# A change to a kernel

A Trainium2 kernel in raw Bass. Each change is traced through the code before it is run; then its result is given, and at the end why.

## The inputs

From the reference program:

~~~python
D_MODEL = 1024
BATCH = 1
SEQ = 256
DEPTH = 2
GRID_W = 64
QBLOCK = 128
NORM_EPS = 1e-6
ROPE_THETA = 10000.0
NEG_INF = -1e30
MLA_HEADS = 8
MLA_Q_RANK = 384
MLA_KV_RANK = 256
MLA_NOPE = 64
MLA_ROPE = 32
MLA_V = 64
DIL_PAIRS = ((128, 1), (512, 4), (2048, 16))
DIL_HALF = 64
DIL_SLOTS = 4
DIL_GROUPS = len(DIL_PAIRS)
DIL_HEADS = DIL_SLOTS * DIL_GROUPS
DIL_HEAD_DIM = 64
GQA_HEADS = 16
GQA_KV_HEADS = 4
GQA_HEAD_DIM = 64
FFN_HIDDEN = -(-8 * D_MODEL // (3 * 256)) * 256
IN_A = MLA_Q_RANK + MLA_KV_RANK + MLA_ROPE
IN_B = 3 * DIL_HEADS * DIL_HEAD_DIM
MIX_IN = IN_A + IN_B
MIX_OUT = MLA_HEADS * MLA_V + DIL_SLOTS * DIL_HEAD_DIM
N_EVEN = (DEPTH + 1) // 2
N_ODD = DEPTH // 2
D_FF = 2816
FFN_RES_WEIGHT = 0.5
GM_WIDTH = 512
GM_GROUPS = 4
GM_CHUNK = 128
RET_HEADS = 4
RET_DK = 64
RET_DV = 128
RET_CHUNK = 128
NSA_HEADS = 8
NSA_KV = 2
NSA_REP = NSA_HEADS // NSA_KV
NSA_DH = 64
CMP_LEN = 32
CMP_STRIDE = 16
CMP_HIDDEN = 128
SLC_BLOCK = 64
N_SELECT = 16
WINDOW = 512
def setup_inputs(seed=0):
    out = dict(first_inputs(seed))
    for name, value in second_inputs(seed + 1).items():
        if name != "x":
            out[name + "_2"] = value
    return out
def setup_inputs(seed=0):
    import zlib
    import numpy as np
    out = dict(_drawn_inputs(seed))
    spreads = {}
    factors = {'mla_q_norm': 8.0,
     'mla_kv_norm': 5.252,
     'mix_norm_c': 5.724,
     'gqa_q_norm': 8.0,
     'gqa_k_norm': 8.0}
    for name, (base, spread) in spreads.items():
        noise = np.random.default_rng([zlib.crc32(name.encode()), seed]).standard_normal(out[name].shape)
        drawn = base * np.exp(spread * noise) if base else spread * noise
        out[name] = __import__('jax').numpy.asarray(drawn.astype(out[name].dtype))
    for name, factor in factors.items():
        out[name] = (out[name] * factor).astype(out[name].dtype)
    return out
~~~

## The kernel

This version passes the check below. Parts that the changes do not touch are left out, as marked.

~~~python
from contextlib import ExitStack
import concourse.bass as bass
import numpy as np
from concourse import mybir
F32 = mybir.dt.float32
F32R = mybir.dt.float32r
ALU = mybir.AluOpType
ACT = mybir.ActivationFunctionType
AX_X = mybir.AxisListType.X
P = 128
S = 256
D = 1024
# ... lines 13 to 18 left out
RQ, RKV = 384, 256
DG, DS = 3, 4
# ... lines 21 to 34 left out
class Plan:
    def __init__(self):
        self.tile, self.step, self.act, self.dve, self.tb = {}, {}, {}, {}, {}
        self.row, self.side, self.end = {}, {}, {}
        self.rows = self.sides = self.ends = 0
        self.tiles = 0
# ... lines 41 to 46 left out
    def more(self, drains, steps_per_tile=1):
        for i, who in enumerate(drains):
# ... lines 49 to 53 left out
    def led_by_pair(self, name, drains, more, pairs=1):
        self.row[name], self.side[name] = self.rows, self.sides
# ... lines 56 to 59 left out
        self.row[name] = self.rows
# ... lines 61 to 72 left out
        self.tb[name] = len(self.copies)
# ... lines 74 to 81 left out
PLAN1.weights("ukv", "AAAA", 4)
PLAN1.batches("dil", "ADADADAA")
PLAN1.batches("mqk", "AAADAAAD")
# ... lines 85 to 92 left out
PLAN1.batches("gqa", "ADADADAAAAAAAAAD")
# ... lines 94 to 103 left out
PLAN2.more(WIN_DRAINS[14:], 2)
PLAN2.batches("cmp", "AA")
PLAN2.pairs("gates", "D" * 12)
PLAN2.batches("ya", "BB")
PLAN2.batches("nsa", "ADADADADADAD")
PLAN2.batches("y", "BB")
PLAN2.weights("branch", "D" * 12, 2)
PLAN2.batches("mix", "BBBB")
PLAN2.product("wo", 4)
PLAN2.batches("n6", "BBBB")
PLAN2.ffn("fb")
TILES = PLAN1.tiles + LAYERS * PLAN2.tiles + 1
SIDES = PLAN1.sides + LAYERS * PLAN2.sides + 1
# ... lines 117 to 123 stand in the diff
def late_copies(name, who):
    return sum(w in (who, "B") for _, w in LATE[:late_no(name) + 1])
class Numbers:
    def __init__(self, l=None):
        self.l = l
        self.plan = PLAN1 if l is None else PLAN2
        p1, p2 = PLAN1, PLAN2
        k = 0 if l is None else l
        def base(a, b):
            return 0 if l is None else a + b * k
        self.tile0_third, self.tile0_slot = divmod(base(p1.tiles, p2.tiles), 3)
        self.step0 = base(len(p1.drains), len(p2.drains))
        self.row0 = base(p1.rows, p2.rows)
# ... lines 137 to 141 left out
        self.tb0_parity = 0 if l is None else len(p1.copies) % 2
# ... lines 143 to 156 left out
    def row(self, stage, pair=0):
# ... lines 158 to 167 left out
        return 3 * self.tile0_third + self.tile0_slot + tile
    def last_step(self, tile):
        if tile < 0:
            return tile
        return self.plan.last_step[tile] if tile < self.plan.tiles else len(self.plan.drains) + tile - self.plan.tiles
    def drained(self, step, who):
        n = "".join(self.plan.drains)[:max(step, 0)].count(who)
        return (self.act0 if who == "A" else self.dve0) + n
    def copied(self, tb, who):
        other = "D" if who == "A" else "A"
        copies = self.plan.copies
        if tb < 0:
            return (self.tb_act0 if who == "A" else self.tb_dve0) + tb
# ... lines 181 to 187 stand in the diff
        return 6 + (self.tb0_parity + tb) % 2 if own is None else own
    def quarters(self, stage):
        order = ((0, 0), (0, 1), (1, 0), (1, 1))
        tb = self.plan.tb[stage]
        return [(tb + j, m, q, self.bank(tb + q) if m == 0 else 2 + q) for j, (m, q) in enumerate(order)]
AG_DIL, AG_MLA, AG_GQA, AG_NSA = 0, 6, 10, 18
CLASSES = 4
def token_order():
    return np.arange(S).reshape(S // CLASSES, CLASSES).T.reshape(-1)
def tables():
    f32 = np.float32
    t = token_order()
    def rope(pos, dim):
# ... lines 201 to 213 left out
    near, far = np.empty((P, 4, M, S), f32), np.empty((P, 8, P), f32)
    for i in range(12):
# ... lines 216 to 219 left out
        if h < 4:
            near[:, i] = halves(table)
        else:
            far[:, i - 4] = table[:P, :P]
    dil = np.concatenate([near.reshape(P, -1), far.reshape(P, -1)], 1)
# ... lines 225 to 246 left out
def build(nc, stream, side, xin, misc, dilb, second, gains, mlag, small, rows, gate_rows, out):
    ctx = ExitStack()
    with ctx:
        base = [16896]
        def gain_no(n):
            return n if type(n) is int and n < 5 else n - 1
        def at(name, off, cols, dt=F32, shape=None):
# ... lines 254 to 297 left out
        near = dbias[:, 0:4 * M * S].rearrange("p (h m k) -> p h m k", h=4, m=M)
        far = dbias[:, 4 * M * S:].rearrange("p (h k) -> p h k", h=8)
# ... lines 300 to 302 left out
        kvTh = at("kvTh", A + 42 * K, 2 * S, F32R, (2, S))
        kvTl = at("kvTl", A + 44 * K, 2 * S, F32R, (2, S))
# ... lines 305 to 320 left out
        og = at("og", A + 18 * K, M * DG * 256, shape=(M, DG, 4, 64))
# ... lines 322 to 347 left out
        def side_of(stage):
            return {"f0": side_opening, "f1": side_first}.get(stage, side_mixer)
# ... lines 350 to 405 left out
        pb = [ctx.enter_context(nc.psum_tensor(f"bank{i}", [P, 512], F32))[:, :] for i in range(8)]
# ... lines 407 to 456 left out
        o_ready = sem("o_ready")
# ... lines 458 to 510 left out
        def rows3(t, kc, w):
            return t[:, 0:kc * w].rearrange("p (k n) -> p k n", k=kc)
        def bank2(i):
            return pb[i].rearrange("p (a n) -> p a n", a=2)
# ... lines 515 to 518 left out
        def mla_groups():
            out = []
            for q in range(2):
                for m in range(M):
                    i = len(out)
                    hs = [4 * q + h for h in range(4)]
                    out.append(dict(
                        q=[mqT[0:DK1, h, m * P:m * P + P] for h in hs], k=[mkT[0:DK1, h, :] for h in hs],
                        v=lambda h, kt, q=q: mkv[:, kt, 4 * q + h, 63:128], vw=65, nk=S, p=P0[i % 2], pt=PT0[i % 2],
                        scale=DK1 ** -0.5, bias=None, out=cat_a[:, m, 256 * q:256 * q + 256].rearrange("p (h d) -> p h d", h=4)))
            return out
        def dil_groups():
            out = []
            for m in range(M):
                for g in range(DG):
# ... lines 534 to 546 stand in the diff
            out = []
            for pair in range(G2 // 2):
                for x_ in range(2):
                    for m in range(M):
                        i = len(out)
                        o = go[:, m, 512 * pair:512 * pair + 512].rearrange("p (h b d) -> p b h d", h=4, b=2)[:, :, 2 * x_:2 * x_ + 2, :]
                        at_ = [(slice(64 * b, 64 * b + 64), 2 * x_ + h) for b in range(2) for h in range(2)]
                        out.append(dict(
                            q=[gqT[r, 4 * pair + h, m * P:m * P + P] for r, h in at_], k=[gkT[r, pair, :] for r, _ in at_],
                            v=lambda s, kt, pair=pair: gv[:, kt, 2 * pair + s // 2, :],
                            vw=65, nk=S, p=P1[i % 2], pt=PT1[i % 2], scale=0.125, bias=None, out=o))
            return out
        def nsa_groups():
            out = []
            for m in range(M):
                for br in range(2):
                    for x_ in range(2):
                        i = len(out)
                        nk_ = P * (m + 1)
                        at_ = [(slice(64 * b, 64 * b + 64), 2 * x_ + h) for b in range(2) for h in range(2)]
                        bias = nbias.rearrange("p (b h) k -> p b h k", b=2)[:, :, 2 * x_:2 * x_ + 2, P * (1 - m):2 * P]
                        out.append(dict(
                            q=[nq[r, h, m * P:m * P + P] for r, h in at_], k=[nk[r, br, 0:nk_] for r, _ in at_],
                            v=lambda s, kt, br=br: nv[:, kt, P * br + 64 * (s // 2):P * br + 64 * (s // 2) + 64], nk=nk_,
                            p=P2[i % 2], pt=PT2[i % 2], scale=1.0, bias=[bias[:, 0], bias[:, 1]],
                            gate=ng[:, m, :, 2 * x_:2 * x_ + 2, 1 + br]))
            return out
        gqa = gqa_groups()
# ... lines 575 to 600 left out
        def _(pool):
# ... lines 602 to 607 left out
            def power(n, src=ms, dst=rstd, e=half, at_=0):
                pool.wait_ge(ms_ready, powers[0] + 1)
                c = slice(at_, at_ + n)
                pool.tensor_tensor(dst[:, c], src[:, c], e[:, c], ALU.pow).then_inc(rstd_ready, 1)
# ... lines 612 to 633 left out
            pool.wait_ge(mx_ready, AG_MLA)
# ... lines 635 to 645 left out
            for s in range(2):
                g4 = ggain[:, 64 * s:64 * s + 64].rearrange("p (a x f) -> p a x f", a=2, x=2)
                for j, angle in enumerate((cos2, sin2, sin2, cos2)):
# ... lines 649 to 740 left out
        def _(pe):
# ... lines 742 to 749 left out
            def bank_free(B, step, first):
                for s, who in ((drain_act, "A"), (drain_dve, "D")):
                    n = B.drained(step if first else step - 1, who)
                    if type(n) is not int or n > 0:
                        pe.wait_ge(s, n)
            def features(B, tile, kc, w, c0, act, o, late=None, chunks=2):
                s = B.slot(tile)
                hi, lo = rows3(whi[s], kc, w), rows3(wlo[s], kc, w)
                for c in range(chunks):
                    for k in range(kc):
                        if late and c == 0 and k == kc // 2:
                            late()
                        cols = slice(c0 + c * P, c0 + c * P + P)
                        last = three(o[:, c, :], (hi[:, k, cols], lo[:, k, cols]), (act[0][:, k, :], act[1][:, k, :]),
                                     k == 0, k == kc - 1)
                return last
            def tokens(B, tile, kc, w, c0, n, act, o, late=None):
                s = B.slot(tile)
                hi, lo = rows3(whi[s], kc, w), rows3(wlo[s], kc, w)
                for m in range(M):
                    for k in range(kc):
# ... lines 771 to 773 left out
                        last = three(o[:, m, 0:n], (act[0][:, k, t], act[1][:, k, t]), (hi[:, k, c0:c0 + n], lo[:, k, c0:c0 + n]),
                                     k == 0, k == kc - 1)
# ... lines 776 to 781 left out
            def bank_used(B, tb):
                n = B.tb0 + tb
                if type(n) is not int or n >= 2:
                    copied(B, tb - 1)
            def batch(B, tb, blocks, rows=P, bank=None, free=False):
                if bank is None and B.own_bank(tb) is None and not free:
                    bank_used(B, tb)
                o = pb[B.bank(tb) if bank is None else bank]
                for i, b in enumerate(blocks):
                    last = pe.transpose(o[0:rows, i * P:i * P + P], b, ident)
                last.then_inc(tb_done, 1)
            def keep_warm(n, bank):
                for _ in range(n):
                    pe.matmul(pb[bank][:, 0:P], ident, ident, start=True, stop=True)
            def turn(B, stage, n, m, q):
                tb, _, _, bank = B.quarters(stage)[2 * m + q]
# ... lines 798 to 800 left out
                batch(B, tb, [y[:, m, (4 * q + k) * P:(4 * q + k + 1) * P] for k in range(4)], bank=bank)
# ... lines 802 to 886 left out
            def dense(B, stage, i, kind, kc=8, w=256, c0=0, n=256, act=(yh, yl), per_tile=1, bank=None, alone=False, late=None, skipped=0, others=False):
                tile, step = B.plan.tile[stage] + i // per_tile - skipped, B.plan.step[stage] + i
                tile_split(B, tile)
                bank_free(B, step, (i == 0 or alone) and not others)
                o = bank2(i % 2 if bank is None else bank)
                if kind == "F":
                    last = features(B, tile, kc, w, c0, act, o, late, n // P)
                else:
                    last = tokens(B, tile, kc, w, c0, n, act, o, late)
                last.then_inc(step_done, 1)
            def ffn(B, stage, f, norm_stage, n, then=None, turn_last=False):
# ... lines 898 to 904 left out
                def up(B, step, bank):
# ... lines 906 to 910 left out
                    for c in range(2):
                        o, cols = bank2(up_banks[bank][c]), slice(c * P, c * P + P)
# ... lines 913 to 964 left out
                    turn(*then, 0, 1)
            def attention(B, stage, groups, ag0, extra=None, needs={}, turned=None, summed=None, ahead_of_values={}):
                first_tb, t = [], B.plan.tb[stage]
                for g in groups:
                    first_tb.append(t)
                    t += g["nk"] // P
                n = len(groups)
                for i in range(n + 2):
                    if i < n:
                        g, a = groups[i], ag0 + i
                        if i in needs:
                            needs[i]()
                        if type(a) is not int or a >= 2:
# ... lines 978 to 983 stand in the diff
                        extra(i)
                    elif i == 1:
                        keep_warm(7, 1)
                    if 1 <= i <= n:
                        g, a, tb = groups[i - 1], ag0 + i - 1, first_tb[i - 1]
                        nt = g["nk"] // P
                        for b in range(nt):
                            hs = range(4) if nt == 1 else (2 * b, 2 * b + 1)
                            pe.wait_ge(p_ready, 2 * a + (2 if nt == 1 else b + 1))
                            batch(B, tb + b, [g["p"][:, h, kt * P:kt * P + P] for h in hs for kt in range(nt)])
                    if i >= 2:
                        g, a, tb = groups[i - 2], ag0 + i - 2, first_tb[i - 2]
                        nt = g["nk"] // P
# ... lines 997 to 1004 left out
                        if type(a) is not int or a >= 1:
                            pe.wait_ge(o_ready, a)
# ... lines 1007 to 1017 left out
            def late_batch(name, blocks):
                if late_no(name):
                    late_copied(LATE[late_no(name) - 1][0])
                for i, b in enumerate(blocks):
                    last = pe.transpose(pb[0][:, i * P:i * P + P], b, ident)
                last.then_inc(late_done, 1)
            def square(B, tb, src, kc, n_blocks, free=False):
                for b in range(n_blocks // 4):
                    batch(B, tb + b, [src(m, 2 * b + k) for k in range(2) for m in range(M)], free=free)
# ... lines 1027 to 1051 left out
                        for k in range(4 * q, 4 * q + 4):
                            if m == 0 and k % 2 == 0:
                                pe.wait_ge(first_lo, k // 2 + 1)
                            last = pe.matmul(pb[0][:, 256 * m:256 * m + 256], yh[:, k, t], lo[:, k, :], start=False, stop=k == 7)
                last.then_inc(step_done, 1)
            opening_step()
            for i in range(1, 9):
                dense(B, "z", i, "T" if i < 3 else "F", n=160 if i == 2 else 256)
            pe.wait_ge(src_ready, 1)
            for m in range(M):
                batch(B, tb + m, [zA[:, m, k * P:k * P + P] for k in range(3)])
            tb_cq, tb_mqk = tb, B.plan.tb["mqk"]
            def queries(i):
# ... lines 1065 to 1071 stand in the diff
            def beside(i):
                if i < 2:
                    dense(B, "z", 9 + i, "T", bank=0, alone=True)
                if i == 0:
                    batch(B, tb_cq + 2, [zA[:, m, RQ + k * P:RQ + k * P + P] for k in range(2) for m in range(M)])
                if i == 2:
                    copied(B, tb_cq + 2)
                    queries(0)
                if i == 3:
                    dense(B, "zv", 0, "T", bank=0, alone=True)
                if i == 4:
                    queries(2)
                if i == 5:
# ... lines 1085 to 1087 left out
                if i == 7:
                    pe.wait_ge(src_ready, 2)
                    head_T(0)
                    head_T(1)
                    pe.wait_ge(drain_act, B.drained(B.plan.step["ukv"] + 4, "A"))
                    pe.wait_ge(kr_spread, 1)
                    head_T(2)
                    head_T(3)
            def behind(i):
                if i == 2:
                    queries(1)
                if i == 4:
                    copied(B, tb_cq + 3)
                    keys_values(0)
                if i == 5:
                    keys_values(2)
            needs = {g: lambda g=g: pe.wait_ge(drain_act, B.drained(B.plan.step["z"] + 7 + g, "A")) for g in range(DG)}
# ... lines 1105 to 1112 stand in the diff
                if i == 4:
                    pe.wait_ge(src_ready, 3)
                    late_batch("cat2", [cat_b[:, m, k * P:k * P + P] for k in range(2) for m in range(M)])
                if i == 5:
                    pe.wait_ge(o_ready, AG_MLA + 2)
                    late_batch("cat0", [cat_a[:, m, k * P:k * P + P] for k in range(2) for m in range(M)])
            pe.wait_ge(one_cols, 1)
            attention(B, "mla", mla_groups(), AG_MLA, between_heads, {0: lambda: copied(B, tb_mqk + 4), 2: lambda: copied(B, tb_mqk + 8)})
            tb = B.plan.tb["ocat"]
            def last_heads():
                pe.wait_ge(o_ready, AG_GQA)
                square(B, tb, lambda m, k: cat_a[:, m, 256 + k * P:256 + k * P + P], 2, 4)
            late_copied("cat2")
# ... lines 1126 to 1135 left out
            def out_blocks(b):
                pe.wait_ge(o_ready, AG_GQA + 2 * b + 2)
# ... lines 1138 to 1143 left out
            def beside(i):
                if i == 1:
                    dense(B, "gqkv", 5, "T", skipped=1)
# ... lines 1147 to 1155 left out
            for i in range(2, 5):
                dense(B, "gqkv", i, "T", skipped=1, late={(1, 0): lambda: batch(B, tb_gqk, head_blocks(0)), (1, 4): lambda: batch(B, tb_gqk + 1, head_blocks(1))} if i == 4 else None)
# ... lines 1158 to 1163 left out
            attention(B, "gqa", gqa, AG_GQA, beside, needs, ahead_of_values={2: third_heads})
# ... lines 1165 to 1168 left out
            def layer(l):
# ... lines 1170 to 1241 left out
                for i in range(2, 14):
                    if i in (4, 8, 10):
                        token_pair(B, "win", i, plan.tile["win"] + i - 1)
                    elif i not in (5, 9, 11):
                        dense(B, "win", i, kinds[i], skipped=1)
# ... lines 1247 to 1264 left out
                def gate_half(h, own=False):
                    p, m = divmod(h, 2)
                    bank_free(B, plan.step["gates"] + h, not own)
# ... lines 1268 to 1310 left out
                attention(B, "nsa", nsa_groups(), AG_NSA + 8 * l, gate_step, summed=values_summed)
# ... lines 1312 to 1354 left out
        def _(act):
            def split(B, tile):
                s = B.slot(tile)
                act.wait_ge(landed[s], B.landed(tile))
                if B.l is not None or tile >= 3:
                    act.wait_ge(step_done, B.step0 + B.last_step(tile - 3) + 1)
                act.activation(whi[s], raw[s], ACT.Copy).then_inc(hi_made, 1)
            def ahead(B, stage, i, per_tile=1):
                if i % per_tile == 0:
                    split(B, B.plan.tile[stage] + i // per_tile + 2)
# ... lines 1365 to 1369 left out
            def hi_T(B, tb, dst, n=512, bank=None):
                act.wait_ge(tb_done, B.tb0 + tb + 1)
                src = pb[B.bank(tb) if bank is None else bank][:, 0:n]
                if len(dst.shape) == 3:
                    src = src.rearrange("p (a n) -> p a n", a=dst.shape[1])
                act.activation(dst, src, ACT.Copy).then_inc(tb_act, 1)
            def plain_T(B, tb, dst, rows_=P):
                if B.plan.copies[tb] == "A":
                    act.wait_ge(tb_done, B.tb0 + tb + 1)
                    act.activation(dst, pb[B.bank(tb)][0:rows_].rearrange("p (a n) -> p a n", a=dst.shape[1]), ACT.Copy).then_inc(tb_act, 1)
            def sumsq(n, parts=range(4)):
                for j in parts:
                    if type(n) is int and n == 0:
# ... lines 1383 to 1386 left out
                    act.activation(y[:, j // 2, c], x[:, j // 2, c], ACT.Square, scale=D ** -0.5,
                                   accum_out=ss[:, j // 2, j % 2:j % 2 + 1]).then_inc(ss_act, 1)
            def hi_norm(B, stage, m, q):
                tb, _, _, bank = B.quarters(stage)[2 * m + q]
                hi_T(B, tb, yh[:, 4 * q:4 * q + 4, m * P:m * P + P], bank=bank)
            def side_split(B, stage):
                hi, src, _ = side_of(stage)
                act.wait_ge(side_in, 16 * (B.side(stage) + 1))
                act.activation(hi, src, ACT.Copy).then_inc(side_hi, 1)
# ... lines 1396 to 1443 left out
            def attention(B, stage, groups, ag0, extra=None, after=None, between=None, copy_leads=(), shared=None):
# ... lines 1445 to 1449 left out
                for i in range(n + 1):
# ... lines 1451 to 1455 left out
                    if i < n:
# ... lines 1457 to 1460 left out
                        if shared is None and g["vw"] == 64 and i >= 4:
                            act.wait_ge(o_ready, a - 3)
                        for h in range(4):
                            src = g["p"][:, h, 0:g["nk"]] if g["bias"] is not None else \
                                pb[2 + 2 * (i % 2) + h // 2][:, (h % 2) * S:(h % 2) * S + S]
                            if g["bias"] is None:
                                ins = act.activation(g["p"][:, h, 0:g["nk"]], src, ACT.Exp, bias=nmx[:, i % 2, h:h + 1], scale=g["scale"])
                            else:
                                d = g["den"][:, h:h + 1] if "den" in g else den[:, i % 4, h:h + 1]
                                ins = act.activation(g["p"][:, h, 0:g["nk"]], src, ACT.Exp, bias=nmx[:, i % 2, h:h + 1],
                                                     scale=g["scale"], accum_out=d)
                            if shared is None and h % 2:
                                ins.then_inc(p_ready, 1)
                        if shared is not None:
# ... lines 1475 to 1477 left out
                    if i < n and shared is not None:
                        act.wait_ge(share_ready, shared + i + 1)
                        for h in range(4):
                            ins = act.activation(g["p"][:, h, 0:g["nk"]], g["p"][:, h, 0:g["nk"]], ACT.Copy, scale=share[:, i % 2, h:h + 1])
# ... lines 1482 to 1490 left out
                    if between:
                        between(i)
# ... lines 1493 to 1506 left out
            for i in range(9):
                ahead(B, "z", i)
                stepped(B, "z", i)
                if i < 3:
                    n = 256 if i < 2 else 160
                    ins = act.activation(zA[:, :, 256 * i:256 * i + n], bank2(i % 2)[:, :, 0:n], ACT.Copy)
                else:
                    ins = act.activation(dqk[:, 2 * i - 6:2 * i - 4, :], bank2(i % 2), ACT.Copy, scale=0.125 if i < 6 else 1.0)
                ins.then_inc(drain_act, 1)
            tb_cq, tb_mqk = B.plan.tb["cq"], B.plan.tb["mqk"]
# ... lines 1517 to 1520 left out
            def values(stage, i, j):
                stepped(B, stage, i)
                act.activation(dv[:, :, 256 * j:256 * j + 256], bank2(0), ACT.Copy).then_inc(drain_act, 1)
            def queries(i):
                stepped(B, "uqa" if i < 2 else "uqb", i % 2)
                act.activation(mq.rearrange("p m h d -> p m (h d)")[:, :, 256 * i:256 * i + 256], bank2(0), ACT.Copy).then_inc(drain_act, 1)
            def keys_values(i):
                stepped(B, "ukv", i)
                kv = bank2(KV_BANKS[i]).rearrange("p m (h d) -> p m h d", h=2)
                act.activation(kasm[:, :, 2 * i:2 * i + 2, 0:64], kv[:, :, :, 0:64], ACT.Copy)
                act.activation(mkv[:, :, 2 * i:2 * i + 2, 64:128], kv[:, :, :, 64:128], ACT.Copy).then_inc(drain_act, 1)
            def group_weights(i):
                if i < 6:
                    split(B, B.plan.tile["uqa"] + i)
                if i == 2:
                    queries(0)
                if i == 4:
                    queries(2)
# ... lines 1539 to 1545 left out
            def projected(i):
                if i < 2:
                    values("z", 9 + i, i)
                if i == 0:
                    hi_T(B, tb_cq + 2, kvTh[:, :, :])
                if i == 2:
                    queries(1)
# ... lines 1553 to 1560 left out
            def head_T(j):
                c = 4 * (j // 4) + 2 * (j % 2)
                plain_T(B, tb_mqk + j, (mqT, mkT)[j // 2 % 2][0:DK1, c:c + 2, :], DK1)
            attention(B, "dil", dil_groups(), AG_DIL, group_weights, projected)
            for j in (0, 1, 2):
                head_T(j)
            def cat_high(name, c):
                act.wait_ge(late_done, late_no(name) + 1)
                act.activation(oTh[:, c:c + 2, :], bank2(0), ACT.Copy).then_inc(late_act, 1)
            def late_heads_T(i):
                if i == 0:
                    for j in (4, 5, 6):
                        head_T(j)
                if i == 4:
                    cat_high("cat2", 0)
            attention(B, "mla", mla_groups(), AG_MLA, late_heads_T, None, lambda i: cat_high("cat0", 2) if i == 4 else None, (3,))
# ... lines 1577 to 1595 left out
            def queries(i, split_ahead=True):
                u = i - 1
                if i < 5 and split_ahead:
                    ahead(B, "gqkv", i - 1)
                stepped(B, "gqkv", i)
                if u >= 2:
                    act.wait_ge(ms_ready, POWERS_GQA + u - 1)
                o = bank2(i % 2)
                act.activation(gsq[u % 2], o, ACT.Square)
                act.activation(gqkv[:, :, 256 * u - 256:256 * u], o, ACT.Copy).then_inc(drain_act, 1)
            for i in range(2, 4):
                queries(i)
            plain_T(B, tb, gkT)
            ahead(B, "gqkv", 3)
# ... lines 1610 to 1615 stand in the diff
                    act.wait_ge(late_done, late_no("heads3") + 1)
                    act.activation(gqT[:, 4:6, :], bank2(0), ACT.Copy).then_inc(late_act, 1)
                if i in outs_turned:
                    outs_high(outs_turned[i])
                if i == 8:
                    ahead(B, "gwo", 0)
# ... lines 1622 to 1628 stand in the diff
            hi_T(B, B.plan.tb["go"], yh[:, 6:8, :])
            ahead(B, "gwo", 2)
            ending(B, 3, "n3")
            ffn(B, "f1", 1, "n3", lambda: side_split(Numbers(0), "fa"))
            def sumsq_scaled(j):
                act.wait_ge(z_ready, j + 1)
                c = slice(512 * (j % 2), 512 * (j % 2) + 512)
                act.activation(zsq[:, j // 2, c], z[:, j // 2, c], ACT.Square, scale=D ** -0.5,
                               accum_out=ss[:, j // 2, 2 + j % 2:3 + j % 2]).then_inc(ss_act, 1)
            def x_scale():
                act.wait_ge(rstd_ready, POWERS_DOUBLE)
                for m in range(M):
                    for q in range(2):
                        c = slice(512 * q, 512 * q + 512)
                        act.activation(xp[:, m, c], z[:, m, c], ACT.Copy, scale=rstd[:, 2 + m:3 + m]).then_inc(x_scaled, 1)
# ... lines 1644 to 1652 left out
            def layer(l):
# ... lines 1654 to 1659 left out
                for i in range(16):
# ... lines 1661 to 1683 left out
                    if i == 14:
                        act.wait_ge(ro_shift, l + 1)
                        for m in range(M):
                            for h in range(HR):
                                j = 4 * m + h
                                ins = act.activation(rnorm[:, m, h * P:h * P + P], pb[4 + m][:, h * P:h * P + P], ACT.Identity,
                                                     bias=ms[:, j:j + 1], scale=rstd[:, j:j + 1])
# ... lines 1691 to 1699 left out
                act.activation(ngf, ngf, ACT.Exp, scale=-1.0).then_inc(ng_exp, 1)
# ... lines 1701 to 1704 left out
                def gate_tanh(h):
# ... lines 1706 to 1708 left out
                    act.activation(g, g, ACT.Tanh, scale=0.5).then_inc(gates_made, 1)
                def compressed_T(m):
                    tb = plan.tb["cmp"] + m
                    act.wait_ge(tb_done, B.tb0 + tb + 1)
                    act.activation(cPT[0:120, m, :], pb[B.bank(tb)][0:120, 0:P], ACT.Copy).then_inc(tb_act, 1)
# ... lines 1714 to 1727 left out
                attention(B, "nsa", nsa_groups(), AG_NSA + 8 * l, beside, lambda i: gate_tanh(2 + i), shared=8 * l)
                ahead(B, "gates", 11)
                gate_tanh(11)
                def mix_high(j):
                    tb, c, m = plan.tb["mix"] + j, j // 2, j % 2
                    act.wait_ge(tb_done, B.tb0 + tb + 1)
                    act.activation(yh[:, 4 * c:4 * c + 4, m * P:m * P + P], pb[B.bank(tb)].rearrange("p (a n) -> p a n", a=4), ACT.Copy,
                                   scale=0.5).then_inc(tb_act, 1)
# ... lines 1736 to 1759 left out
        def _(dve):
# ... lines 1761 to 1781 left out
            def ahead(B, stage, i, per_tile=1):
                if i % per_tile == 0:
                    split(B, B.plan.tile[stage] + i // per_tile + 2)
            def stepped(B, stage, i):
                dve.wait_ge(step_done, B.step0 + B.plan.step[stage] + i + 1)
            def lo_T(B, tb, dst, hi, n=512, bank=None):
                dve.wait_ge(tb_act, B.copied(tb + 1, "A"))
                src = pb[B.bank(tb) if bank is None else bank][:, 0:n]
                if len(dst.shape) == 3:
                    src = src.rearrange("p (a n) -> p a n", a=dst.shape[1])
                dve.tensor_tensor(dst, src, hi.bitcast(F32), ALU.subtract).then_inc(tb_dve, 1)
            def plain_T(B, tb, dst, rows_=P):
                if B.plan.copies[tb] == "D":
                    dve.wait_ge(tb_done, B.tb0 + tb + 1)
                    dve.tensor_copy(dst, pb[B.bank(tb)][0:rows_].rearrange("p (a n) -> p a n", a=dst.shape[1])).then_inc(tb_dve, 1)
# ... lines 1797 to 1818 left out
            def lo_norm(B, stage, m, q):
                tb, _, _, bank = B.quarters(stage)[2 * m + q]
                sl = (slice(None), slice(4 * q, 4 * q + 4), slice(m * P, m * P + P))
                lo_T(B, tb, yl[sl], yh[sl], bank=bank)
            def side_split(B, stage):
                hi, src, lo = side_of(stage)
                dve.wait_ge(side_hi, B.side(stage) + 1)
                dve.tensor_tensor(lo, src, hi.bitcast(F32), ALU.subtract).then_inc(side_lo, 1)
# ... lines 1827 to 1920 left out
            def ffn(B, stage, f, weight, n, norm_stage, then=None, dst=y, beside=None, following=None, classed=False):
# ... lines 1922 to 1925 left out
                def hidden(B, chunks, gates_made, i, j, step, first=False):
                    if not first:
                        ahead(B, stage, step - 1)
                    gate, up = (bank2(b) for b in ((6, 7), (0, 1))[j % 2])
# ... lines 1930 to 1946 left out
                def hidden_turned(m):
                    dve.wait_ge(ht_done, 2 * f + m + 1)
                    src = pb[4 + m][:, 0:256].rearrange("p (c t) -> p c t", c=2)
                    if classed:
                        src = src.rearrange("p c (r a) -> p c a r", r=CLASSES // M)
# ... lines 1952 to 1954 left out
                    dve.tensor_copy(hi, src).then_inc(hh_made, 1)
                    dve.wait_ge(hh_made, NF * f + m + 1)
                    dve.tensor_tensor(lo, src, hi.bitcast(F32), ALU.subtract).then_inc(h_ready, 1)
# ... lines 1958 to 1983 left out
            def attention(B, stage, groups, ag0, drain, extra=None, before=None, between=None, ends=None):
                first_tb, t = [], B.plan.tb[stage]
                for g in groups:
                    first_tb.append(t)
                    t += g["nk"] // P
                n = len(groups)
                for i in range(n + 2):
                    if i < n:
                        g, a = groups[i], ag0 + i
                        nk_ = g["nk"]
                        dve.wait_ge(sc_done, a + 1)
                        if type(a) is not int or a >= 2:
                            dve.wait_ge(p_ready, 2 * a - 2)
                        mxo = g["mx"] if "mx" in g else mx[:, i % 2, :]
# ... lines 1998 to 2006 stand in the diff
                            for h2 in range(2):
                                ins = dve.tensor_reduce(mxo[:, 2 * h2:2 * h2 + 2], bank2(2 + 2 * (i % 2) + h2), AX_X, ALU.max)
                            link(ins)
                        dve.tensor_scalar(nmx[:, i % 2, :], mxo, -g["scale"], None, ALU.mult).then_inc(mx_ready, 1)
                    if extra:
                        extra(i)
                    if 1 <= i <= n:
                        g, a, tb = groups[i - 1], ag0 + i - 1, first_tb[i - 1]
                        nt = g["nk"] // P
                        if i - 1 >= 2:
                            dve.wait_ge(o_done, a - 1)
                        for b in range(nt):
                            plain_T(B, tb + b, pt_part(g, b))
                    if between:
                        between(i)
                    if i >= 2 and drain:
                        g, a = groups[i - 2], ag0 + i - 2
                        if before:
                            before(i - 2)
                        dve.wait_ge(o_done, a + 1)
                        drain(g, i - 2, pb[1][:, 0:4 * g["vw"]].rearrange("p (h d) -> p h d", h=4))
                    if ends:
                        ends(i)
            def normalize(g, i, o):
                link(dve.reciprocal(rec, o[:, :, 0]))
                o = o[:, :, 1:65]
                if len(g["out"].shape) == 4:
                    o = o.rearrange("p (b h) d -> p b h d", b=2)
                    dve.tensor_tensor(g["out"], o, bc(rec.rearrange("p (b h) -> p b h", b=2), 64), ALU.mult).then_inc(o_ready, 1)
                else:
                    dve.tensor_tensor(g["out"], o, bc(rec, 64), ALU.mult).then_inc(o_ready, 1)
# ... lines 2038 to 2056 left out
            for j, (c0, n) in enumerate(((0, RQ), (RQ, RKV))):
                for m in range(M):
                    ins = dve.tensor_tensor_reduce(out=y[:, m, 0:n], in0=zA[:, m, c0:c0 + n], in1=zA[:, m, c0:c0 + n], scale=1.0,
# ... lines 2060 to 2063 left out
            for j, (c0, n) in enumerate(((0, RQ), (RQ, RKV))):
                for m in range(M):
                    ins = dve.scalar_tensor_tensor(out=zA[:, m, c0:c0 + n], in0=zA[:, m, c0:c0 + n], scalar=rstd[:, 2 * j + m:2 * j + m + 1],
                                                   in1=mlagain[:, c0:c0 + n], op0=ALU.mult, op1=ALU.mult)
# ... lines 2068 to 2080 left out
            tb_cq, tb_mqk = B.plan.tb["cq"], B.plan.tb["mqk"]
# ... lines 2082 to 2096 left out
            def head_T(j):
                c = 4 * (j // 4) + 2 * (j % 2)
                plain_T(B, tb_mqk + j, (mqT, mkT)[j // 2 % 2][0:DK1, c:c + 2, :], DK1)
            def beside(i):
                if i < 5:
                    split(B, B.plan.tile["uqa"] + i)
                if i == 0:
                    lo_T(B, tb_cq + 2, kvTl, kvTh)
# ... lines 2105 to 2108 left out
                if i == 7:
                    head_T(1)
                    head_T(3)
# ... lines 2112 to 2124 left out
            def og4(m, g):
                return og[:, m, g, :, :].rearrange("p (b a) d -> p b a d", b=2)
            def drain(g, i, o):
                m, k = divmod(i, DG)
                if k == 0:
                    dve.tensor_copy(g["out"], o).then_inc(o_ready, 1)
                    weights_start(m)
                    return
                dve.tensor_tensor(g["out"], o, bc(wd[:, m, k, :], 64), ALU.mult).then_inc(o_ready, 1)
                cat = cat_b[:, m, :].rearrange("p (a b d) -> p b a d", a=2, b=2)
                if k == 1:
                    first = og[:, m, 0, :, :]
                    link(dve.tensor_tensor(first, first, bc(wd[:, m, 0, :], 64), ALU.mult))
                    dve.wait_ge(o_ready, i + 1)
                    link(dve.tensor_tensor(cat, og4(m, 0), og4(m, 1), ALU.add))
                else:
                    dve.wait_ge(o_ready, i + 1)
# ... lines 2142 to 2145 left out
            attention(B, "dil", dil_groups(), AG_DIL, drain, beside, lambda i: weights(i // DG) if i % DG == 1 else None)
            def late_heads_T(i):
                if i == 0:
                    head_T(7)
                if i == 5:
                    cat_low("cat0", 2)
            def cat_low(name, c):
                dve.wait_ge(late_act, late_copies(name, "A"))
                dve.tensor_tensor(oTl[:, c:c + 2, :], bank2(0), oTh[:, c:c + 2, :].bitcast(F32), ALU.subtract).then_inc(late_dve, 1)
            attention(B, "mla", mla_groups(), AG_MLA, normalize, late_heads_T, between=lambda i: cat_low("cat2", 0) if i == 4 else None)
# ... lines 2156 to 2192 left out
            def heads_copied(u):
                dve.wait_ge(late_done, late_no(f"heads{u}") + 1)
                dve.tensor_copy(gqT[:, 2 * u - 2:2 * u, :], bank2(0)).then_inc(late_dve, 1)
# ... lines 2196 to 2205 left out
            def outs_low(b):
                dve.wait_ge(late_act, late_copies(f"outs{b}", "A"))
                dve.tensor_tensor(yl[:, 2 * b:2 * b + 2, :], bank2(0), yh[:, 2 * b:2 * b + 2, :].bitcast(F32), ALU.subtract).then_inc(late_dve, 1)
# ... lines 2209 to 2211 left out
            def between(i):
# ... lines 2213 to 2219 left out
            attention(B, "gqa", gqa, AG_GQA, normalize, beside, between=between, ends=ends)
# ... lines 2221 to 2229 left out
            def layer(l):
# ... lines 2231 to 2238 left out
                for i in range(2, 14):
# ... lines 2240 to 2251 left out
                    o = bank2(i % 2)
# ... lines 2253 to 2280 left out
                    if i == 4:
# ... lines 2282 to 2293 left out
                        for c0, op in ((0, ALU.mult), (512, ALU.add)):
                            for m in range(M):
                                ins = dve.tensor_tensor(vA[:, m, :], vA[:, m, :], lng[:, c0:c0 + 512], op)
# ... lines 2297 to 2311 left out
                    for h in {10: (0, 1), 11: (2,), 12: (3,)}.get(i, ()):
# ... lines 2313 to 2416 left out
                attention(B, "nsa", groups, AG_NSA + 8 * l, None, beside)
# ... lines 2418 to 2420 left out
                def mix_low(j):
# ... lines 2422 to 2424 left out
                    dve.scalar_tensor_tensor(out=yl[sl], in0=pb[B.bank(tb)].rearrange("p (a n) -> p a n", a=4), scalar=0.5, in1=yh[sl].bitcast(F32),
# ... lines 2426 to 2466 left out
def weight_tile(parts, k_rows):
    w = np.concatenate(parts, 1)
    kc = k_rows // P
    t = w.reshape(kc, P, -1).transpose(1, 0, 2).reshape(P, -1)
# ... lines 2471 to 2473 left out
def weight_stream(a):
    tiles, beside = [], []
# ... lines 2476 to 2499 left out
    uq, ukv = a["mla_w_uq"][0].reshape(RQ, -1), a["mla_w_ukv"][0].reshape(RKV, -1)
# ... lines 2501 to 2503 left out
    cols(ukv, (0,), 1024)
# ... lines 2505 to 2512 left out
    for l in range(LAYERS):
# ... lines 2514 to 2518 left out
        queries = [weight_tile([part(2560 + 64 * h) for h in (j, j + 4, j + 1, j + 5)], D) for j in (0, 2)]
# ... lines 2520 to 2522 left out
        tiles.append(queries[0])
        halves([w[:, 1536:2048]], tiles)
        halves([w[:, 2048:2560]], tiles)
        tiles.append(queries[1])
# ... lines 2527 to 2547 left out
def layer_small(a, l):
    ws = a["gm_ws_2"][l].transpose(2, 0, 1).reshape(P, -1)
    bs = a["gm_bs_2"][l].T
# ... lines 2551 to 2584 left out
~~~

## The check

Each version is built for the chip and then run in the instruction-level simulator with its race detector on. The run must end, and the outputs must be finite and agree with the reference within bounds. A version can fail by a data race, a semaphore race, a deadlock, NaN or inf, wrong values, a read of memory that it has not written, or a refusal by the build. The simulator fills memory that was never written with NaN and refuses most reads of bytes that still belong to an earlier tile.

## Change 1, to the kernel above

~~~diff
--- before.py
+++ after.py
@@ -117,7 +117,7 @@
 assert len(PLAN2.copies) % 2 == 0
 GATE_BANKS = (0, 1, 0, 1) + (0,) * 8
 BRANCH_BANKS = (2, 3, 0, 1)
-KV_BANKS = (0, 0, 0, 3)
+KV_BANKS = (0, 3, 0, 3)
 LATE = (("cat2", "B"), ("cat0", "B"), ("heads2", "D"), ("heads3", "A"), ("heads4", "D"), ("outs0", "B"), ("outs1", "B"), ("outs2", "B"))
 def late_no(name):
     return [n for n, _ in LATE].index(name)
@@ -181,7 +181,7 @@
         return (self.tb_act0 if who == "A" else self.tb_dve0) + sum(c != other for c in copies[:tb])
     def own_bank(self, tb):
         if self.l is None:
-            return {2: 0, 3: 3, 6: 0}.get(tb - self.plan.tb["mqk"])
+            return {2: 0, 3: 3, 6: 0, 7: 1}.get(tb - self.plan.tb["mqk"])
         return {0: 2, 1: 3}.get(tb - self.plan.tb["cmp"])
     def bank(self, tb):
         own = self.own_bank(tb)
@@ -534,13 +534,13 @@
                     i = len(out)
                     own = g > 0
                     nk_, k0 = (P, P * m) if own else (S, 0)
-                    bias = [far[:, 4 * g + 2 * j - 4:4 * g + 2 * j - 2, :] if own else near[:, 2 * j:2 * j + 2, m, :] for j in range(2)]
+                    bias = [near[:, 2 * j:2 * j + 2, m, :] for j in range(2)]
                     at_ = [(slice(64 * (s % 2), 64 * (s % 2) + 64), 2 * g + s // 2) for s in SLOT_HEADS]
                     out.append(dict(
                         q=[dqk[r, c, m * P:m * P + P] for r, c in at_],
                         k=[dqk[r, 6 + c, k0:k0 + nk_] for r, c in at_],
                         v=lambda s, kt, g=g, b0=k0 // P: dv[:, b0 + kt, 256 * g + 64 * SLOT_HEADS[s]:256 * g + 64 * SLOT_HEADS[s] + 64], vw=64, nk=nk_, p=P0[i % 2], pt=PTD[i % 2],
-                        scale=1.0, bias=bias, out=og[:, m, g, :, :],
+                        scale=1.0, bias=[far[:, 4 * g - 4:4 * g, :]] if own else bias, out=og[:, m, g, :, :],
                         mx=mxd[:, m, g, :], den=dend[:, m, g, :]))
             return out
         def gqa_groups():
@@ -978,6 +978,8 @@
                             pe.wait_ge(p_ready, 2 * a - 2)
                         for h in range(4):
                             o = pb[2 + 2 * (i % 2) + h // 2][:, (h % 2) * S:(h % 2) * S + g["nk"]]
+                            if g["bias"] is not None and len(g["bias"]) == 1:
+                                o = pb[2 + 2 * (i % 2)][:, h * P:h * P + P]
                             last = pe.matmul(o, g["q"][h], g["k"][h], start=True, stop=True)
                         last.then_inc(sc_done, 1)
                     if extra:
@@ -1065,7 +1067,7 @@
                 dense(B, "uqa" if i < 2 else "uqb", i % 2, "T", kc=3, w=512 if i < 2 else 256, c0=256 * (i % 2), act=(cqTh, cqTl), per_tile=2,
                       bank=0, alone=True)
             def keys_values(i):
-                dense(B, "ukv", i, "T", kc=2, w=1024, c0=256 * i, act=(kvTh, kvTl), per_tile=4, bank=KV_BANKS[i], alone=True, others=i == 3)
+                dense(B, "ukv", i, "T", kc=2, w=1024, c0=256 * i, act=(kvTh, kvTl), per_tile=4, bank=KV_BANKS[i], alone=True, others=i > 0)
             def head_T(j):
                 src = (mq, kasm)[j // 2 % 2]
                 batch(B, tb_mqk + j, [src[:, m, 4 * (j // 4) + 2 * (j % 2) + k, :] for k in range(2) for m in range(M)], DK1)
@@ -1105,8 +1107,10 @@
             attention(B, "dil", dil_groups(), AG_DIL, beside, needs, behind)
             def between_heads(i):
                 if i == 0:
-                    for j in range(4, 8):
+                    for j in range(4, 7):
                         head_T(j)
+                    pe.wait_ge(o_ready, AG_MLA)
+                    head_T(7)
                 if i == 1:
                     copied(B, tb_mqk + 7)
                     keep_warm(7, 0)
@@ -1610,6 +1614,8 @@
             plain_T(B, tb + 1, gqT[:, 0:2, :])
             queries(4, False)
             def between(i):
+                if i == 1:
+                    queries(5)
                 if i == 3:
                     ahead(B, "gqkv", 4)
                 if i == 2:
@@ -1622,7 +1628,7 @@
             def outs_high(b):
                 act.wait_ge(late_done, late_no(f"outs{b}") + 1)
                 act.activation(yh[:, 2 * b:2 * b + 2, :], bank2(0), ACT.Copy).then_inc(late_act, 1)
-            attention(B, "gqa", gqa, AG_GQA, None, lambda i: queries(5) if i == 1 else None, between, (4, 5, 6, 7))
+            attention(B, "gqa", gqa, AG_GQA, None, None, between, (4, 5, 6, 7))
             outs_high(2)
             side_split(B, "f1")
             ahead(B, "gwo", 1)
@@ -1998,9 +2004,10 @@
                         if g["bias"] is not None:
                             if i >= 2:
                                 dve.wait_ge(tb_done, B.tb0 + first_tb[i - 2] + groups[i - 2]["nk"] // P)
-                            for h2 in range(2):
-                                src = bank2(2 + 2 * (i % 2) + h2)[:, :, 0:nk_]
-                                ins = dve.tensor_tensor(g["p"][:, 2 * h2:2 * h2 + 2, 0:nk_], src, g["bias"][h2], ALU.add)
+                            n_heads = 4 // len(g["bias"])
+                            for b, tab_ in enumerate(g["bias"]):
+                                src = pb[2 + 2 * (i % 2) + b].rearrange("p (a n) -> p a n", a=n_heads)[:, :, 0:nk_]
+                                ins = dve.tensor_tensor(g["p"][:, n_heads * b:n_heads * b + n_heads, 0:nk_], src, tab_, ALU.add)
                             link(ins)
                             link(dve.tensor_reduce(mxo, g["p"][:, :, 0:nk_], AX_X, ALU.max))
                         else:
~~~

### Trace

1. Diff, in order.
 - `KV_BANKS`: ukv step 1 moves from PSUM bank 0 to bank 3 (PE writer, ACT reader).
 - `own_bank`: mqk batch 7 moves from bank 6/7 to bank 1.
 - `dil_groups`: groups with `own` get a one-entry bias list, `far[:, 4g-4:4g, :]`, shape (P, 4, 128).
 - PE `attention`: one-entry groups put all four heads' scores in `pb[2 + 2*(i%2)]`.
 - PE `keys_values`: `others=i > 0` weakens the drain wait of steps 1 and 2.
 - `between_heads`: `head_T(7)` follows `pe.wait_ge(o_ready, AG_MLA)`.
 - ACT gqa: `queries(5)` moves from `after` to `between` at i == 1.
 - DVE `attention`: the bias add loops over the list, with `n_heads = 4 // len`.

2. Is bank 3 free for ukv step 1? Dil groups are i = 0..5 with g = 0, 1, 2, 0, 1, 2. Group 0 uses banks 2 and 3, group 1 bank 4, group 2 bank 2, group 3 banks 4 and 5, group 4 bank 2, group 5 bank 4. So bank 3 is last read by the DVE add of group 0. From a = 2 on, PE passes `pe.wait_ge(p_ready, 2 * a - 2)`. With a = 2 that is 2, which ACT reaches only after both exp pairs of group 0, and those follow `mx_ready`, hence the add. The lines that call steps 1 and 3 are left out, but steps count in order: step 0 is in `behind(4)` and step 2 in `behind(5)`, so step 1 lies between them, long after group 0. Free.

3. Do the weakened waits cover each reuse? With `first` False, `bank_free` waits for drains before `step - 1`. Step 1 (bank 3) skips only step 0's drain, which is in bank 0. Step 2 (bank 0) waits for step 0's drain and skips step 1's, in bank 3. Step 3 (bank 3) waits for step 1's. ACT reads `bank2(KV_BANKS[i])`, the same table. `head_T(2)` (bank 0) and `head_T(3)` (bank 3) follow `B.drained(B.plan.step["ukv"] + 4, "A")`, which covers all four. The mla scores take bank 3 after `copied(B, tb_mqk + 4)`. Every reuse is ordered.

4. Can `head_T(7)` overwrite a live bank 1? AG_MLA is 6. The printed dil `drain` increments `o_ready` once per group, on the instruction that reads `pb[1]`, so 6 means all six outputs have left bank 1. `batch` skips `bank_used` because `own_bank` is not None, so the explicit wait carries this alone, and it is enough. The DVE side, `plain_T` for "D" at index 7 of "AAADAAAD", reads `pb[B.bank(tb)]`, now bank 1. The next bank 1 writer is the value matmul of mla group 0 at i = 2, after `needs[2]`, `copied(B, tb_mqk + 8)`, which counts batch 7's copy. `keep_warm(7, 0)` at i = 1 touches bank 0, after `copied(B, tb_mqk + 7)` has covered batch 6.

5. Could that wait hang? PE waits at mla i = 0 for the drain of dil group 5, which needs `o_done` from value matmuls issued at dil i = 7, earlier in PE's queue. In that DVE iteration `head_T(1)` copies nothing (entry "A") and `head_T(3)` needs a transpose PE issued in `beside(7)`. None of these needs PE work after the wait. No cycle appears in the printed lines.

6. Moving batch 7 out of banks 6/7: does it disturb others? `bank` takes the parity of `tb` itself, so no other batch changes bank; one user merely leaves the rotation. `bank_used` still waits on copies of all batches up to tb - 2, which is stricter than needed here.

7. `queries(5)` in `between` at i = 1: it waits for gqkv step 5, which PE issues in `beside(1)` ahead of that iteration's transposes, and for `POWERS_GQA + 3`. The place of `after` within ACT's loop is left out, but `between` runs in the same iteration, and the step does not need ACT's copy of P. PE's wait for this drain before value matmuls reach bank 1 is in left-out lines. Nothing printed here shows a fault.

8. DVE shapes. For `own`, `n_heads` is 4, `b` is 0 and `src` is `pb[2 or 4]` as (P, 4, 128); the destination `g["p"][:, 0:4, 0:128]` and the table `far[:, 4g-4:4g, :]` match it. With g = 1 the slice is 0:4, with g = 2 it is 4:8, and `far` has 8 heads. For near and nsa groups `n_heads` is 2, bank `2 + 2*(i%2) + b`, the old addresses. One PSUM input and one SBUF input per add is legal. PE's columns `h * P:h * P + P` agree with the DVE view, so the values line up.

9. May the four score matmuls share a bank? The lines are `o = pb[2 + 2 * (i % 2)][:, h * P:h * P + P]` and `pe.matmul(o, g["q"][h], g["k"][h], start=True, stop=True)`. Operands come from `at_`: partitions `slice(64 * (s % 2), 64 * (s % 2) + 64)` for s in `SLOT_HEADS`. That constant is left out, but the four slots are the four heads of `DS = 4`, and `og4` with its "(b a)" order against `cat`'s "(a b d)" points to slots 0 and 1 having s even and slots 2 and 3 s odd. Before, `h // 2` chose the bank, so the even pair (rows 0-63) wrote one bank and the odd pair (rows 64-127) the other.

10. Now, for dil i = 1, bank 4 receives heads 0 and 1 from row tile 0 and heads 2 and 3 from row tile 64, all with 128 output partitions, hence the same four quadrants. No wait stands between them; only the last carries `sc_done`. The Trainium skill's "TensorE: Matmul & The Clock Gate" says matmuls in distinct row groups run concurrently, starting about 4 ns apart. Queue order therefore does not separate head 1 from head 2.

11. Do disjoint columns excuse it? The Trainium skill's "PSUM — Partial Sum Buffer" says different row tiles may not access one bank at the same time, that software must keep them apart, and that such writes into one bank × quadrant raise a collision at 4 or more fp32 columns per matmul. Here each writes 128. Disjoint columns do not help, since the bank is one RAM per partition. Any permutation of the four slots keeps both row halves in the one bank, so the unseen order cannot rescue it.

12. Do the near, gqa and nsa groups show the same pattern? gqa and nsa build `at_` with `for b in range(2) for h in range(2)`, so each pair in a bank shares a row half; near groups still split by `h // 2`. Only the new one-bank path mixes halves, four times (i = 1, 2, 4, 5).

13. `start=True` on four regions of one bank: each clears the bits, but none accumulates afterwards, so no sum is lost. Values alone would be right.

14. Weighing: the bank moves, waits, shapes and ACT move show no fault on printed lines. What remains is the unordered pair of row-tile writes into one bank at dil group 1, first met at i = 1. It breaks a stated rule of the chip, and it should surface as a PSUM bank conflict between two PE matmuls; the residual doubt is whether the race detector models PE row tiles. The forecast is a data race.

Verdict before the run: it fails with a data race (chance of passing: 30 in 100).

### Result

The version failed with a data race.

~~~text
PsumBankConflict: PSUM bank conflict (core 0): PE WRITE(bank4) and the earlier PE WRITE(bank4) both use PSUM bank 4, partitions 0-31, and nothing orders them: the earlier instruction is PE instruction #536 and engine PE is only synchronized with PE instructions through #475. PSUM collision: two Tensor Engine matmuls from different row tiles (stationary operands at SBUF partitions 0 and 64, tiling mode 64x128) write the same PSUM bank quadrant (partitions 0-127 and 0-127) without ordering. The PE array runs different row tiles of one tiling mode concurrently; on trn2 this is NRT error 1004 (PSUM_COLLISION) at 4 or more fp32 columns per matmul and silently wrong sums at 1-2 columns.
Prior Instruction I-1121 :  PE Matmult out=[dt.float32@bank4_set+128:[[512, 128], [1, 128]]] in=[dt.float32@dqk_78_set+2304:[[3072, 64], [1, 128]], dt.float32@dqk_78_set+768:[[3072, 64], [1, 128]]] start_tensor_calc=True stop_tensor_calc=True tile_size=(64, 128) tile_position=(0, 0) 
Current Instruction I-1122 :  PE Matmult out=[dt.float32@bank4_set+256:[[512, 128], [1, 128]]] in=[dt.float32@dqk_78_set+198656:[[3072, 64], [1, 128]], dt.float32@dqk_78_set+197120:[[3072, 64], [1, 128]]] start_tensor_calc=True stop_tensor_calc=True tile_size=(64, 128) tile_position=(64, 0) 
~~~

## Trying a fix

Steps 9 to 11 of the trace found this fault. The message's I-1121 is head 1 of dil group 1 (bank4+128, SBUF partition 0), and I-1122 is head 2 (bank4+256, partition 64). A repair must order those row tiles while keeping the one-bank scores: a completion wait between heads 1 and 2.

~~~diff
--- before.py
+++ after.py
@@ -456,4 +456,5 @@
         o_done = sem("o_done")
         o_ready = sem("o_ready")
+        row_half_done = sem("row_half_done")
         h_ready = sem("h_ready")
         silu_done = sem("silu_done")
@@ -970,4 +971,5 @@
                     t += g["nk"] // P
                 n = len(groups)
+                row_halves = 0
                 for i in range(n + 2):
                     if i < n:
@@ -979,7 +981,13 @@
                         for h in range(4):
                             o = pb[2 + 2 * (i % 2) + h // 2][:, (h % 2) * S:(h % 2) * S + g["nk"]]
-                            if g["bias"] is not None and len(g["bias"]) == 1:
+                            one_bank = g["bias"] is not None and len(g["bias"]) == 1
+                            if one_bank:
                                 o = pb[2 + 2 * (i % 2)][:, h * P:h * P + P]
+                                if h == 2:
+                                    pe.wait_ge(row_half_done, row_halves)
                             last = pe.matmul(o, g["q"][h], g["k"][h], start=True, stop=True)
+                            if one_bank and h == 1:
+                                row_halves += 1
+                                last.then_inc(row_half_done, 1)
                         last.then_inc(sc_done, 1)
                     if extra:
~~~

Head 1's matmul now increments a new semaphore on completion, and head 2 waits for it, so the two row tiles no longer overlap. Only four dil groups use the path, with counts 1 to 4, and each wait depends on earlier PE work, so no deadlock arises. The new risks are one more semaphore, since the helper's body is left out, and a hidden second fault around `queries(5)`, whose neighbours are not printed. A pass is likely. Chance of passing: 82 in 100.

The patched version passed the check.

The pass confirms that the completion wait between heads 1 and 2 orders the two row tiles for the race detector and adds no deadlock; the patched version was not run on a chip. The patch cures the fault. It keeps the one-bank scores and the single bias add, and gives up the overlap of the two row halves in the four groups with `g > 0`. The other printed score groups need no mending.

## Why change 1 failed

The deciding rule is in the message and in the Trainium skill's "PSUM — Partial Sum Buffer": matmuls from different row tiles of one tiling mode may not write one bank × quadrant at the same time, and software must order them. Before the change, `h // 2` gave each row half its own bank. A chip would be harmed too: each matmul writes 128 columns, and both sources give error 1004 from 4 upward.

The trace in hindsight. The forecast was right, and steps 9 to 11 decided it. Step 9 inferred the order of `SLOT_HEADS` from `og4` and `cat`, and the message agrees. Step 11 rightly made the verdict independent of that order. Step 14's doubt whether the detector models row tiles is settled: it does.

The patched version keeps the bank moves, the weakened drain waits, the `head_T(7)` wait, the moved `queries(5)` and the one-bank bias add. Its pass supports steps 2 to 8 in the simulator, though no run tested any of these edits alone.

To carry over. When a change packs several matmul outputs into one PSUM bank, compare the start partitions of their operands: outputs from different row tiles of one tiling mode that write the same quadrant of the bank need separate banks or an ordering between them, even when their columns are disjoint.
